# A change to a kernel

A Trainium2 kernel in raw Bass for eight cores. Each change is traced through the code before it is run; then its result is given, and at the end why.

## The inputs

From the reference program:

~~~python
D_MODEL = 1024
BATCH = 32
SEQ = 256
DEPTH = 2
DEC_BATCH = 4
DEC_SEQ = 1024
GRID_W = 64
W_MIX = D_MODEL
W_RET = 3 * D_MODEL // 8
H_RET = 6
DK_RET = W_RET // H_RET
DV_RET = W_RET // H_RET
W_SSD = 3 * D_MODEL // 8
P_SSD = 64
H_SSD = W_SSD // P_SSD
N_SSD = 128
G_SSD = 2
SSD_CONV = 4
CONV_CH = W_SSD + 2 * G_SSD * N_SSD
W_LRU = W_MIX - W_RET - W_SSD
LRU_BLOCKS = 4
LRU_BW = W_LRU // LRU_BLOCKS
LRU_CONV = 4
LRU_C = 8.0
D_FF = ((8 * D_MODEL // 3 + 127) // 128) * 128
FFN_CONV = 3
CHUNK = 64
ROPE_BASE = 10000.0
EPS = 1e-6
IN_DIM = 4 * W_RET + W_SSD + CONV_CH + H_SSD + 2 * W_LRU
F32 = jnp.float32
def setup_inputs(seed: int = 0) -> dict:
    key = jax.random.key(seed)
    ks = jax.random.split(key, 40)
    nrm = lambda k, shape, s: jax.random.normal(k, shape, F32) * s
    gain = lambda k, shape: 1.0 + nrm(k, shape, 0.02)
    g0 = 1.0 - 2.0 ** (-5.0 - jnp.arange(H_RET, dtype=F32))
    ret_base = jnp.log(g0) - jnp.log1p(-g0)
    dt0 = jnp.exp(jax.random.uniform(ks[16], (DEPTH, 2, H_SSD), F32, math.log(1e-3), math.log(1e-1)))
    u0 = jax.random.uniform(ks[26], (DEPTH, 2, W_LRU), F32, 0.9, 0.999)
    a0 = u0 ** (1.0 / LRU_C)
    return {
        "x_prompt": nrm(ks[0], (BATCH, SEQ, D_MODEL), 1.0),
        "x_sample": nrm(ks[1], (DEC_BATCH, DEC_SEQ, D_MODEL), 1.0),
        "c": nrm(ks[2], (DEC_BATCH, D_MODEL), 1.0),
        "c_ctx": nrm(ks[3], (D_MODEL,), 1.0),
        "state_ret": nrm(ks[4], (DEC_BATCH, DEPTH, 2, H_RET, DK_RET, DV_RET), 1.0),
        "state_ssd": nrm(ks[5], (DEC_BATCH, DEPTH, 2, H_SSD, N_SSD, P_SSD), 0.1),
        "state_lru": nrm(ks[6], (DEC_BATCH, DEPTH, 2, W_LRU), 0.5),
        "w_ada": nrm(ks[7], (DEPTH, D_MODEL, 6 * D_MODEL), 0.5 * D_MODEL ** -0.5),
        "b_ada": nrm(ks[8], (DEPTH, 6 * D_MODEL), 0.01),
        "norm1_g": gain(ks[9], (DEPTH, D_MODEL)),
        "norm2_g": gain(ks[10], (DEPTH, D_MODEL)),
        "w_in": nrm(ks[11], (DEPTH, D_MODEL, IN_DIM), D_MODEL ** -0.5),
        "ret_decay": ret_base + nrm(ks[12], (DEPTH, 2, H_RET), 0.1),
        "ret_norm_g": gain(ks[13], (DEPTH, W_RET)),
        "ssd_conv_w": nrm(ks[14], (DEPTH, SSD_CONV, CONV_CH), SSD_CONV ** -0.5),
        "ssd_conv_b": nrm(ks[15], (DEPTH, CONV_CH), 0.01),
        "ssd_dt_bias": dt0 + jnp.log(-jnp.expm1(-dt0)),
        "ssd_a_log": jnp.log(jax.random.uniform(ks[17], (DEPTH, 2, H_SSD), F32, 1.0, 16.0)),
        "ssd_d": gain(ks[18], (DEPTH, H_SSD)),
        "ssd_norm_g": gain(ks[19], (DEPTH, W_SSD)),
        "lru_conv_w": nrm(ks[20], (DEPTH, LRU_CONV, W_LRU), LRU_CONV ** -0.5),
        "lru_conv_b": nrm(ks[21], (DEPTH, W_LRU), 0.01),
        "lru_w_a": nrm(ks[22], (DEPTH, 2, LRU_BLOCKS, LRU_BW, LRU_BW), LRU_BW ** -0.5),
        "lru_b_a": nrm(ks[23], (DEPTH, 2, W_LRU), 0.01),
        "lru_w_x": nrm(ks[24], (DEPTH, 2, LRU_BLOCKS, LRU_BW, LRU_BW), LRU_BW ** -0.5),
        "lru_b_x": nrm(ks[25], (DEPTH, 2, W_LRU), 0.01),
        "lru_lambda": jnp.log(a0) - jnp.log1p(-a0),
        "w_out": nrm(ks[27], (DEPTH, W_MIX, D_MODEL), W_MIX ** -0.5),
        "ffn_w_up": nrm(ks[28], (DEPTH, D_MODEL, 2 * D_FF), D_MODEL ** -0.5),
        "ffn_conv_w": nrm(ks[29], (DEPTH, FFN_CONV, 2 * D_FF), FFN_CONV ** -0.5),
        "ffn_conv_b": nrm(ks[30], (DEPTH, 2 * D_FF), 0.01),
        "ffn_w_down": nrm(ks[31], (DEPTH, D_FF, D_MODEL), D_FF ** -0.5),
        "final_norm_g": gain(ks[32], (D_MODEL,)),
    }
~~~

## The kernel

This version passes the check below. Parts that the changes do not touch are left out, as marked.

~~~python
import numpy as np
from contextlib import ExitStack
import concourse.bass as bass
import concourse.mybir as mybir
from concourse.bass_utils import run_bass_kernel_spmd
F32 = mybir.dt.float32
BF16 = mybir.dt.bfloat16
AF = mybir.ActivationFunctionType
ALU = mybir.AluOpType
AX = mybir.AxisListType
D = 1024
L = 2
NSEG = 6
SEGT = 256
T = NSEG * SEGT
NT = T // 128
W_RET = 384
W_SSD = 384
N_SSD = 128
CONV_CH = 896
W_LRU = 256
D_FF = 2816
IN_DIM = 3334
EPS = 1e-6
EXTRA = 204768
GROUPS = ((0, 4), (4, 2))
PK_N1, PK_N2, PK_BADA, PK_RNG, PK_SNG = 0, 8, 16, 64, 67
PK_SCW, PK_SCB, PK_LCW, PK_LCB, PK_LBA, PK_LBX, PK_LLAM = 70, 98, 105, 113, 115, 119, 123
PK_FCW, PK_FCB, PK_RDEC, PK_DTB, PK_ALOG, PK_SSDD = 128, 260, 304, 322, 334, 346
NPK = 352
CT_P, CT_N, CT_I, CT_E, NCT = 0, 384, 768, 1280, 1284
def piece_list():
    pl = []
    for i in range(12):
        pl.append((("ada", i), "w_ada", i * 512, 512, D))
    for pi, nm in enumerate(("q", "k", "v", "g")):
        pl.append(((nm,), "w_in", pi * 384, 384, D))
    pl.append((("z",), "w_in", 1536, 384, D))
    pl.append((("dt",), "w_in", 2816, 6, D))
    pl.append((("xbc", 0), "w_in", 1920, 512, D))
    pl.append((("xbc", 1), "w_in", 2432, 384, D))
    pl.append((("lru",), "w_in", 2822, 512, D))
    for fc in range(8):
        pl.append((("out", fc), "w_out", fc * 128, 128, D))
    for pi in range(6):
        nfc = 4 if pi < 5 else 2
        pl.append((("upv", pi), "ffn_w_up", pi * 512, nfc * 128, D))
        pl.append((("upg", pi), "ffn_w_up", D_FF + pi * 512, nfc * 128, D))
    for fc in range(8):
        pl.append((("dn", fc), "ffn_w_down", fc * 128, 128, D_FF))
    return pl
def piece_offsets():
    offs, o = {}, 0
    for (name, srcn, col0, ncols, K) in piece_list():
        offs[name] = (o, K // 128, ncols)
        o += (K // 128) * ncols
    return offs, o
class Marks:
    def __init__(self, nc, stack, known):
        self.nc, self.stack, self.known = nc, stack, known
        self.sems, self.count, self.value = {}, {}, {}
    def sem(self, name):
        if name not in self.sems:
            self.sems[name] = self.stack.enter_context(self.nc.semaphore(name))
            self.count[name] = 0
        return self.sems[name]
    def tick(self, name, *key, by=1):
        sem = self.sem(name)
        self.count[name] += by
        assert (name, key) not in self.value, (name, key)
        self.value[name, key] = self.count[name]
        return sem, by
    def note(self, name, *key):
        self.sem(name)
        self.value[name, key] = self.count[name]
    def at(self, name, *key):
        return self.sem(name), (self.known[name, key] if self.known else 1)
class Lane:
    def __init__(self, e):
        self.e, self.met = e, {}
    def wait_ge(self, sem, value):
        if value > self.met.get(id(sem), 0):
            self.met[id(sem)] = value
            self.e.wait_ge(sem, value)
class Arena:
    def __init__(self, nc, base=16512, limit=229344):
        self.nc, self.base, self.top, self.limit, self.n, self.peak = nc, base, base, limit, 0, base
    def alloc(self, name, shape, dt):
        nbytes = int(np.prod(shape[1:])) * (4 if dt == F32 else 2)
        off = (self.top + 31) // 32 * 32
        assert off + nbytes <= self.limit, f"SBUF overflow allocating {name}: {off + nbytes}"
        self.top = off + nbytes
        self.peak = max(self.peak, self.top)
        self.n += 1
        return self.nc.alloc_sbuf_tensor_at(f"{name}_{self.n}", list(shape), dt, offset=off)
    def mark(self):
        return self.top
    def release(self, m):
        self.top = m
def bc(ap, shape):
    return ap.to_broadcast(list(shape))
class Obj:
    pass
def emit(known):
    nc = bass.Bass("TRN2", target_bir_lowering=False)
    din = lambda name, shape: nc.dram_tensor(name, list(shape), F32, kind="ExternalInput").ap()
    dout = lambda name, shape: nc.dram_tensor(name, list(shape), F32, kind="ExternalOutput").ap()
# ... lines 108 to 119 left out
    POFF, WTOT = piece_offsets()
# ... lines 121 to 125 left out
    with ExitStack() as st:
        M = Marks(nc, st, known)
        at, tick = M.at, M.tick
        AR = Arena(nc)
        pd = [st.enter_context(nc.psum_tensor(f"psd{i}", [128, 1024], F32)) for i in range(4)]
# ... lines 131 to 155 left out
        NSLOT = 3
        wbuf = [AR.alloc(f"wbuf{i}", [128, 4096], BF16) for i in range(NSLOT)]
        here = AR.mark()
        AR.release(EXTRA)
        wbuf += [AR.alloc(f"wbuf{NSLOT + i}", [128, 4096], BF16) for i in range(3)]
        AR.release(here)
        TRI = [cmat[:, 0, :], cmat[:, 1, :]]
        STRICT = [cmat[:, 2, :], cmat[:, 3, :]]
        ONESF = cmat[:, 4, :]
# ... lines 165 to 168 left out
        def layout(nseg):
            B = Obj()
# ... lines 171 to 180 left out
            R = Obj()
# ... lines 182 to 210 left out
            U = Obj()
# ... lines 212 to 219 left out
            U.lst = AR.alloc("lst", [128, nseg, 4], F32)
            B.lru = U
            AR.release(mixer)
            Z = Obj()
            Z.SZ = AR.alloc("SZtok", [128, nch, 384], BF16)
            Z.BCT = AR.alloc("BCT", [128, 4, ntok], BF16)
            Z.XS = AR.alloc("XStok", [128, nch, 384], BF16)
            Z.Bt = AR.alloc("Btok", [128, nch, 256], BF16)
            Z.dt = AR.alloc("dtT", [128, 2, nch, 6], F32)
            Z.la = AR.alloc("laT", [128, 2, nch, 6], F32)
            Z.sm = AR.alloc("smT", [128, 3, 2, nch, 6], F32)
            Z.dte = AR.alloc("dte", [128, 2, nch, 6], F32)
            Z.S0 = AR.alloc("S0s", [128, 2, 384], F32)
            proj = AR.mark()
            Z.ca = [AR.alloc(f"cacc{i}", [128, 2, 256], F32) for i in range(4)]
            Z.xsb = [AR.alloc(f"xsb{i}", [128, 512], BF16) for i in range(2)]
            AR.release(proj)
            Z.X = AR.alloc("X", [128, 2, 6, 128], F32)
            Z.W = [AR.alloc(f"Wd{i}", [128, 2, 384], F32) for i in range(2)]
            Z.Sm = AR.alloc("Sm", [128, 2, 2, 128], F32)
            Z.A = [AR.alloc(f"As{i}", [128, 2, 6, 128], BF16) for i in range(2)]
            Z.V = [AR.alloc(f"V{i}", [128, 2, 384], BF16) for i in range(2)]
            Z.S = [AR.alloc(f"Sst{i}", [128, 2, 384], F32) for i in range(3)]
            Z.Vs = [AR.alloc(f"Vss{i}", [128, 2, 384], BF16) for i in range(2)]
            Z.t = [AR.alloc(f"ti{i}", [128, 2, 384], F32) for i in range(1)]
            Z.un = [AR.alloc(f"unb{i}", [128, 384], BF16) for i in range(2)]
            Z.ss = AR.alloc("ss", [128, 2], F32)
            Z.jk = AR.alloc("junk", [128, 384], BF16)
            AR.release(top)
            Z.Sbf = AR.alloc("Sbfs", [128, nch, 2, 384], BF16)
            B.ssd = Z
            AR.release(top)
            B.h2T = AR.alloc("h2T", [128, 8, nseg, 258], BF16)
            B.actT = AR.alloc("actT", [128, 22, ntok], BF16)
            proj = AR.mark()
            B.n2 = (AR.alloc("sq", [128, 8, 512], BF16), AR.alloc("rstd2", [128, nseg // 2, 512], F32), AR.alloc("tmpx", [128, 4, 512], F32))
            AR.release(proj)
            B.uacc = [AR.alloc(f"uacc{i}", [128, 2, 256], F32) for i in range(8)]
            return B
        bufs = [layout(nseg) for (_, nseg) in GROUPS]
        AR.release(top)
        fin = (AR.alloc("sq", [128, 8, 512], BF16), AR.alloc("rstd", [128, 512], F32))
        yo = AR.alloc("yo", [128, 2, 512], F32)
        ADA = {(0, 0): dict(q=(4,), k=(5,), v=(6, 7), s=(8, 9, 10, 11)), (0, 1): dict(q=(0,), k=(1,), v=(2, 3), s=(4, 5)),
               (1, 0): dict(q=(6,), k=(7,), v=(8, 9), s=(10, 11)), (1, 1): dict(q=(), k=(), v=(), s=())}
        order = [(0, 0, ("ada", i)) for i in range(4)]
        for l in range(L):
            for g in range(2):
                la = 1 if (l, g) == (0, 1) else l
                for n in ("q", "k", "v", "g"):
                    order += [(l, g, (n,))] + [(la, 0, ("ada", i)) for i in ADA[l, g].get(n, ())]
                order += [(la, 0, ("ada", i)) for i in ADA[l, g]["s"]]
                order += [(l, g, (n,)) for n in ("lru", "dt", "z")]
                order += [(l, g, ("xbc", 0)), (l, g, ("xbc", 1))]
                order += [(l, g, ("out", fc)) for fc in range(8)]
                for pi in range(6):
                    order += [(l, g, ("upv", pi)), (l, g, ("upg", pi))]
                order += [(l, g, ("dn", fc)) for fc in range(8)]
        place = {k: i for i, k in enumerate(order)}
        slot_of, before = [], []
        free = {s: -1 for s in range(6)}
        for i, (l, g, name) in enumerate(order):
            wide = place[l, 0, ("out", 2)] <= i < (place[1, 0, ("q",)] if l == 0 else len(order))
            s = min((s for s in free if wide or s < NSLOT), key=lambda s: free[s])
            slot_of.append(s)
            before.append(free[s])
            free[s] = i
        USER = dict(ada="pe_ada", q="pe_rp", k="pe_rp", v="pe_rp", g="pe_rp", z="pe_sz", dt="pe_sdt", xbc="pe_sx",
                    lru="pe_lg", out="pe_out", upv="pe_up", upg="pe_up", dn="pe_dn")
        def wview(i):
            _, nk, ncols = POFF[order[i][2]]
            return bass.AP(wbuf[slot_of[i]], 0, [[4096, 128], [ncols, nk], [1, ncols]])
        def load_upto(q, e, l, g, name):
            for i in range(load_upto.n, place[l, g, name] + 1):
                pl, _, pname = order[i]
                s, j = slot_of[i], before[i]
                if j >= 0:
                    q.wait_ge(*at(USER[order[j][2][0]], "piece", j))
                if s >= NSLOT and (j < 0 or j < place[pl, 0, ("out", 0)]):
                    for other in ("pe", "act", "dve"):
                        q.wait_ge(*at(f"end_{other}", pl, 0, "ssdscan"))
                    for o in OUTS:
                        q.wait_ge(*at(o, "end", pl, 0, "ssdscan"))
                off, nk, ncols = POFF[pname]
                e.dma_start(out=wbuf[s][:, 0:nk * ncols], in_=wpk_d[pl][:, off:off + nk * ncols]).then_inc(*tick(f"w{s}", i, by=16))
            load_upto.n = max(load_upto.n, place[l, g, name] + 1)
        load_upto.n = 0
        OUTS = ["out_S0", "out_S1", "out_S2", "out_lru", "out_ret"]
        def stage_end(q, e, me, *k):
            if me != "sp":
                e.drain().then_inc(*tick(f"end_{me}", *k))
            for other in ("pe", "act", "dve", "pool"):
                if other != me:
                    q.wait_ge(*at(f"end_{other}", *k))
            for o in OUTS if k[-1] in ("retscan", "ssdscan", "lru") else ():
                if me == "sp":
                    M.note(o, "end", *k)
                q.wait_ge(*at(o, "end", *k))
        def pair(t):
            return t[:].rearrange("p (a b) -> p a b", a=2)
        def chunk(h, kc, c):
            return h[:, kc, c // 2, 1 + c % 2 * 128:129 + c % 2 * 128]
        both = [(l, g, seg0, nseg) for l in range(L) for g, (seg0, nseg) in enumerate(GROUPS)]
        def sp_ret(q, e, l, g, R, seg0, nseg):
            ntok = nseg * SEGT
            if g == 0:
                for d in range(2):
                    e.dma_start(out=R.S0[:, d, :], in_=s0ret_d[l, d]).then_inc(*tick("ld_s0", l, g, "ret", d, by=16))
                for i in range(2):
                    e.dma_start(out=R.rope[i][:], in_=rope_d[i, seg0 * SEGT:seg0 * SEGT + ntok, :].rearrange("(c p) f -> p c f", p=128)).then_inc(*tick("ld_rope", l, i, by=16))
            for n in range(nseg):
                q.wait_ge(*(at("dve_rS", l, n) if g == 0 else at("act_kv", l, g, n)))
                for d in range(2):
                    s = n if d == 0 or g == 1 else nseg - 1 - n
                    e.dma_start(out=oret_d[seg0 + s, l, d], in_=R.KVs[:, s, d, :]).then_inc(*tick("out_ret", l, g, n, d, by=16))
        def sp_program(e):
            q = Lane(e)
            for l in range(L):
                e.dma_start(out=pk[:, l, :], in_=pk_d[l]).then_inc(*tick("ld_c", "pk", l, by=16))
                e.dma_start(out=s0lru[:, l, :], in_=s0lru_d[l]).then_inc(*tick("ld_c", "s0", l, by=16))
            e.dma_start(out=pkf[:], in_=pkf_d).then_inc(*tick("ld_c", "pkf", by=16))
            e.dma_start(out=flags[:], in_=flags_d).then_inc(*tick("ld_c", "flags", by=16))
            for j in range(5):
                e.dma_start(out=cmat[:, j, :], in_=cmat_d[j]).then_inc(*tick("ld_c", "cmat", j, by=16))
            for kc in range(8):
                e.dma_start(out=cTf[:, kc, :], in_=cT_d[kc * 128:(kc + 1) * 128, :]).then_inc(*tick("ld_c", "cT", kc, by=16))
            e.dma_start(out=bufs[0].ctab[:], in_=ctab_d).then_inc(*tick("ld_tab", 0, by=16))
            for g, ts_ in ((0, slice(0, 1024)), (1, slice(1024, 1536))):
                for kc in range(8):
                    e.dma_start(out=xT[:, kc, ts_], in_=xT_d[kc * 128:(kc + 1) * 128, ts_]).then_inc(*tick(f"ld_x{g}", kc, by=16))
            stage_end(q, e, "sp", "setup")
            for l, g, seg0, nseg in both:
                B, nch = bufs[g], nseg * 2
                gt0, ntok = seg0 * SEGT, nseg * SEGT
                if g == 0 and l > 0:
                    e.dma_start(out=B.ctab[:], in_=ctab_d).then_inc(*tick("ld_tab", l, by=16))
                stage_end(q, e, "sp", l, g, "start")
                stage_end(q, e, "sp", l, g, "norm1")
                sp_ret(q, e, l, g, B.ret, seg0, nseg)
                stage_end(q, e, "sp", l, g, "retscan")
                q.wait_ge(*at("dve_lst", l, g))
                e.dma_start(out=olru_d[l, :, seg0:seg0 + nseg, :], in_=B.lru.lst[:]).then_inc(*tick("out_lru", l, g, by=16))
                stage_end(q, e, "sp", l, g, "lru")
                for d in range(2):
                    e.dma_start(out=B.ssd.S0[:, d, :], in_=s0ssd_d[l, d]).then_inc(*tick("ld_s0", l, g, "ssd", d, by=16))
                stage_end(q, e, "sp", l, g, "ssdproj")
# ... lines 366 to 378 left out
        def pe_piece(q, l, g, name):
            i = place[l, g, name]
            q.wait_ge(*at(f"w{slot_of[i]}", i))
            return wview(i), i
        def pe_norm(q, e, k, sq, ntb):
            for tb in range(ntb):
                for kc in range(8):
                    q.wait_ge(*at("act_sq", *k, tb, kc))
                    if kc == 0 and tb > 0:
                        q.wait_ge(*at("act_rstd", *k, tb - 1))
                    ins = e.matmul(out=ps[1][:, :], lhsT=onesb[:], rhs=sq[:, kc, :], start=(kc == 0), stop=(kc == 7))
                    ins.then_inc(*tick("pe_sumsq", *k, tb, kc))
        def pe_ret(q, e, l, g, R, hT, nseg):
            nch, ntb = nseg * 2, nseg // 2
            K = (l, g)
            def turn(i):
                src = R.qtmp[i % 4][:] if i < nch else R.Ktok[:, i - nch, :]
                q.wait_ge(*(at("dve_rope", *K, i) if g == 0 else at("act_rp", *K, i)))
                if i >= 2:
                    q.wait_ge(*at("act_rT", *K, i - 2))
                for fc in range(3):
                    ins = e.matmul(out=ps[5 + i % 2][:, fc * 128:(fc + 1) * 128], lhsT=src[:, fc * 128:(fc + 1) * 128], rhs=identb[:], start=True, stop=True)
                ins.then_inc(*tick("pe_rT", *K, i))
            for pi, nm in enumerate(("q", "k", "v")):
# ... lines 403 to 413 left out
                M.note("pe_rp", "piece", wi)
                for piece in ADA[l, g][nm] if nm != "v" else ():
                    pe_ada(q, e, 1 if (l, g) == (0, 1) else l, piece)
            q.wait_ge(*at("dve_vc", *K, nch - 1))
            q.wait_ge(*at("act_rT", *K, 2 * nch - 1))
            for n in range(nseg):
# ... lines 420 to 428 left out
                ins.then_inc(*tick("pe_rkv", *K, n))
            for piece in ADA[l, g]["v"]:
                pe_ada(q, e, 1 if (l, g) == (0, 1) else l, piece)
            wv, wi = pe_piece(q, l, g, ("g",))
# ... lines 433 to 442 left out
            def scores(x):
                tb, fc, s2, hp = x // 12, x // 4 % 3, x // 2 % 2, x % 2
                seg = slice((2 * tb + s2) * 256, (2 * tb + s2 + 1) * 256)
                if x >= 3:
                    q.wait_ge(*at("dve_rA", *K, x - 3))
                for jb in range(2):
                    c = 2 * (2 * tb + s2) + jb
                    ins = e.matmul(out=ps[x % 3][:, jb * 256:(jb + 1) * 256], lhsT=R.KTp[:, hp, fc, c * 128:(c + 1) * 128], rhs=R.QT[:, fc, seg], start=True, stop=True)
                ins.then_inc(*tick("pe_rsc", *K, x))
            def variance(y):
                q.wait_ge(*at("act_rsq", *K, y))
                if y > 0:
                    q.wait_ge(*at("act_rln", *K, y - 1))
                e.matmul(out=ps[5], lhsT=blk64[:], rhs=R.sq[y % 2][:], start=True, stop=True).then_inc(*tick("pe_rvar", *K, y))
            scores(0)
            for x in range(12 * ntb):
# ... lines 459 to 461 left out
                if x + 1 < 12 * ntb:
                    scores(x + 1)
                late = ADA[l, g]["s"]
                if x % 5 == 4 and x // 5 < len(late):
                    pe_ada(q, e, 1 if (l, g) == (0, 1) else l, late[x // 5])
                q.wait_ge(*at("dve_rA", *K, x))
                if x % 4 == 0 and y >= 2:
                    q.wait_ge(*at("dve_ryt", *K, y - 2))
                for jb in range(2):
                    ins = e.matmul(out=oc, lhsT=R.Vp[:, 2 * s + jb, 2 * fc + hp, :], rhs=R.A[x % 3][:, jb, :], start=(hp == 0 and jb == 0), stop=(g == 1 and hp == 1 and jb == 1))
                ins.then_inc(*tick("pe_ro", *K, x))
                if hp == 1 and g == 0:
                    q.wait_ge(*at("pool_Qs", l, s))
                    q.wait_ge(*at("dve_rSbf", l, nseg - 1))
                    for d in range(2):
                        ins = e.matmul(out=oc, lhsT=R.Sbf[:, s, d, fc, :], rhs=R.Qs[s % 2][:, d, fc, :], start=False, stop=(d == 1))
                    ins.then_inc(*tick("pe_rin", l, x))
                if x % 4 == 1 and y > 0:
                    variance(y - 1)
            variance(3 * ntb - 1)
        def pe_lru(q, e, l, g, U, hT, nseg):
            ntb = nseg // 2
            K = (l, g)
            wv, wi = pe_piece(q, l, g, ("lru",))
            q.wait_ge(*at("dve_halo1", *K))
            for i in range(2 * ntb):
# ... lines 488 to 512 left out
        def pe_ssdproj(q, e, l, g, Z, hT, nseg):
            nch, ntb = nseg * 2, nseg // 2
            K = (l, g)
# ... lines 516 to 536 left out
            def turn(i):
                fc, p = divmod(i, ntb)
                q.wait_ge(*at("act_xs", *K, i))
                if i > 0:
                    q.wait_ge(*at("act_xsT", *K, i - 1))
                for c in range(4):
                    src = Z.xsb[i % 2][:, c * 128:(c + 1) * 128] if fc < 3 else Z.BCT[:, fc - 3, (4 * p + c) * 128:(4 * p + c + 1) * 128]
                    ins = e.matmul(out=ps[7][:, c * 128:(c + 1) * 128], lhsT=src, rhs=identb[:], start=True, stop=True)
                ins.then_inc(*tick("pe_xsT", *K, i))
            for x in range(7 * ntb):
                fc, p = divmod(x, ntb)
                if fc % 4 == 0 and p == 0:
                    wv, wi = pe_piece(q, l, g, ("xbc", fc // 4))
                if x >= 3:
                    q.wait_ge(*at("dve_conv", *K, x - 3))
# ... lines 552 to 556 left out
                ins.then_inc(*tick("pe_sx", *K, x))
                if fc in (3, 6) and p == ntb - 1:
                    M.note("pe_sx", "piece", wi)
                if 2 <= x < 5 * ntb + 2:
# ... lines 561 to 563 left out
        def pe_ssdscan(q, e, l, g, Z, nch):
            K = (l, g)
# ... lines 566 to 587 left out
            def turn(c):
                q.wait_ge(*at("act_un", *K, c))
                if c > 0:
                    q.wait_ge(*at("act_syc", *K, c - 1))
                for fc in range(3):
                    ins = e.matmul(out=ps[5][:, fc * 128:(fc + 1) * 128], lhsT=Z.un[c % 2][:, fc * 128:(fc + 1) * 128], rhs=identb[:], start=True, stop=True)
                ins.then_inc(*tick("pe_syT", *K, c))
            decay(0)
            for c in range(nch):
                if c + 1 < nch:
                    decay(c + 1)
                q.wait_ge(*at("act_Sbf", *K, max(c, nch - 1 - c)))
                if c > 0:
                    q.wait_ge(*at("dve_st", *K, c - 1, 0))
# ... lines 602 to 618 left out
        def pe_ada(q, e, l, piece):
            wv, wi = pe_piece(q, l, 0, ("ada", piece))
            for j4 in range(4):
                fc = piece * 4 + j4
                for kc in range(8):
                    ins = e.matmul(out=ps[7][:, fc * 2:fc * 2 + 2], lhsT=wv[:, kc, j4 * 128:(j4 + 1) * 128], rhs=scT[:, kc, :], start=(kc == 0), stop=(kc == 7))
            ins.then_inc(*tick("pe_ada", "piece", wi))
        def pe_square(q, e, l, g, i, ntb, sq):
            q.wait_ge(*at("act_sq2", l, g, i))
            e.matmul(out=ps[6 + i % ntb], lhsT=onesb[:], rhs=sq[:, i % 8, :], start=(i // ntb == 0), stop=(i // ntb == 7)).then_inc(*tick("pe_sumsq2", l, g, i))
        def pe_program(e):
# ... lines 630 to 632 left out
            for l, g, seg0, nseg in both:
                B, nch, ntb = bufs[g], nseg * 2, nseg // 2
                hT = B.hT
                if l == 0 and g == 0:
                    q.wait_ge(*at("act_scT"))
                    for piece in range(4):
# ... lines 639 to 643 left out
                stage_end(q, e, "pe", l, g, "retscan")
                pe_lru(q, e, l, g, B.lru, hT, nseg)
                stage_end(q, e, "pe", l, g, "lru")
                pe_ssdproj(q, e, l, g, B.ssd, hT, nseg)
                stage_end(q, e, "pe", l, g, "ssdproj")
# ... lines 649 to 679 left out
                for fc in range(8):
                    wv, wi = pe_piece(q, l, g, ("dn", fc))
                    for tb in range(ntb):
                        i = fc * ntb + tb
# ... lines 684 to 695 left out
        def act_norm(q, e, k, bufs3, ntb, seg0, hT, Ax, sh0):
            sq, rstd, tmpx = bufs3 if len(bufs3) == 3 else (*bufs3, None)
            for tb in range(ntb):
                t0 = (seg0 + 2 * tb) * SEGT
# ... lines 700 to 731 left out
        def B_ycT(g):
            return bufs[g].ycT
# ... lines 734 to 748 left out
        def act_ret(q, e, l, g, R, nseg):
            nch, ntb = nseg * 2, nseg // 2
            K = (l, g)
# ... lines 752 to 764 left out
            for i in range(3 * nch):
                if i >= 2 * nch or g == 1:
                    q.wait_ge(*at("pe_rp", *K, i))
                if i >= 2 * nch:
# ... lines 769 to 798 left out
        def act_lru(q, e, l, g, U, nseg):
            ntb = nseg // 2
            K = (l, g)
# ... lines 802 to 839 left out
        def act_ssdproj(q, e, l, g, Z, nseg):
            nch, ntb = nseg * 2, nseg // 2
            K = (l, g)
# ... lines 843 to 851 left out
            def turned(i):
                fc, p = divmod(i, ntb)
                dst = Z.XS[:, 4 * p:4 * p + 4, fc * 128:(fc + 1) * 128] if fc < 3 else Z.Bt[:, 4 * p:4 * p + 4, (fc - 3) * 128:(fc - 2) * 128]
                q.wait_ge(*at("pe_xsT", *K, i))
                e.activation(out=dst, in_=ps[7].rearrange("p (a b) -> p a b", a=4), func=AF.Copy).then_inc(*tick("act_xsT", *K, i))
            def gated(x):
                fc, p = divmod(x, ntb)
                q.wait_ge(*at("dve_conv", *K, x))
                if fc < 3 and x >= 2:
                    q.wait_ge(*at("pe_xsT", *K, x - 2))
                dst = Z.xsb[x % 2][:] if fc < 3 else Z.BCT[:, fc - 3, p * 512:(p + 1) * 512]
                e.activation(out=dst.rearrange("p (a b) -> p a b", a=2), in_=Z.ca[x % 4][:], func=AF.Silu).then_inc(*tick("act_xs", *K, x))
# ... lines 864 to 877 left out
        def act_ssdscan(q, e, l, g, Z, nch, seg0):
            K = (l, g)
            for n in range(nch):
# ... lines 881 to 884 left out
                for d in range(2):
                    c = n if d == 0 else nch - 1 - n
                    seg = seg0 + c // 2
                    fl = flags[:, seg:seg + 1] if d == 0 else flags[:, seg + 1:seg + 2]
                    ins = e.activation(out=Z.Sbf[:, c, d, :], in_=Z.S[n % 3][:, d, :], func=AF.Copy if n == 0 or n % 2 else AF.Identity, scale=1.0 if n == 0 or n % 2 else fl)
                ins.then_inc(*tick("act_Sbf", *K, n))
            def weights(c):
                q.wait_ge(*at("pe_sE", *K, c))
                if c >= 2:
                    q.wait_ge(*at("dve_As", *K, c - 2))
                e.activation(out=Z.W[c % 2][:], in_=pair(pd[0])[:, :, 0:384], func=AF.Exp).then_inc(*tick("act_W", *K, c))
            def out(c):
                q.wait_ge(*at("pe_syT", *K, c))
                for fc in range(3):
                    ins = e.activation(out=B_ycT(g)[:, 3 + fc, c * 128:(c + 1) * 128], in_=ps[5][:, fc * 128:(fc + 1) * 128], func=AF.Copy, scale=pk[:, l, PK_SNG + fc:PK_SNG + fc + 1])
                ins.then_inc(*tick("act_syc", *K, c))
# ... lines 901 to 920 left out
        def act_program(e):
# ... lines 922 to 929 left out
            q.wait_ge(*at("act_set", 1))
            e.activation(out=tmp4[:], in_=tmp4[:], func=AF.Ln, bias=1.0).then_inc(*tick("act_set", "lru"))
            stage_end(q, e, "act", "setup")
            q.wait_ge(*at("dve_eps"))
            for l, g, seg0, nseg in both:
# ... lines 935 to 944 left out
                stage_end(q, e, "act", l, g, "retscan")
                act_lru(q, e, l, g, B.lru, nseg)
                stage_end(q, e, "act", l, g, "lru")
                act_ssdproj(q, e, l, g, B.ssd, nseg)
                stage_end(q, e, "act", l, g, "ssdproj")
# ... lines 950 to 968 left out
        def dve_norm(q, e, k, bufs3, ntb, seg0):
            for tb in range(ntb):
                t0 = (seg0 + 2 * tb) * SEGT
                q.wait_ge(*at("act_rstd", *k, tb))
                for kc in range(8):
                    if kc >= 4 or tb > 0:
                        q.wait_ge(*at("act_h", *k, *((tb, kc - 4) if kc >= 4 else (tb - 1, kc + 4))))
                    e.tensor_tensor(out=bufs3[2][:, kc % 4, :], in0=xT[:, kc, t0:t0 + 512], in1=bufs3[1][:] if k[2] == 1 else bufs3[1][:, tb, :], op=ALU.mult).then_inc(*tick("dve_tmpx", *k, tb, kc))
        def dve_mod(q, e, l, p0, p1):
            c = slice(p0 * 4, p1 * 4)
            q.wait_ge(*at("pe_ada", "piece", place[l, 0, ("ada", p1 - 1)]))
            e.tensor_tensor(out=modT[:, l, c, :], in0=ps[7][:, p0 * 8:p1 * 8].rearrange("p (a b) -> p a b", b=2), in1=bc(pk[:, l, PK_BADA + p0 * 4:PK_BADA + p1 * 4].unsqueeze(2), [128, (p1 - p0) * 4, 2]), op=ALU.add).then_inc(*tick("dve_ada", l, p0))
            q.wait_ge(*at("dve_ada", l, p0))
            for Ax, sc0, ng in ((A1, 8, PK_N1), (A2, 32, PK_N2)):
                if p0 * 4 < sc0 + 8 <= p1 * 4:
                    e.tensor_scalar(out=Ax[:, l], in0=modT[:, l, sc0:sc0 + 8, :], scalar1=1.0, scalar2=None, op0=ALU.add).then_inc(*tick("dve_ada", l, "s", sc0))
                    q.wait_ge(*at("dve_ada", l, "s", sc0))
                    e.tensor_tensor(out=Ax[:, l], in0=Ax[:, l], in1=bc(pk[:, l, ng:ng + 8].unsqueeze(2), [128, 8, 2]), op=ALU.mult).then_inc(*tick("dve_mod", l, sc0))
# ... lines 987 to 1006 left out
        def dve_ret(q, e, l, g, B, seg0, nseg):
            R = B.ret
            nch, ntb = nseg * 2, nseg // 2
            K = (l, g)
# ... lines 1011 to 1069 left out
            def normed(y):
                tb, fc = y // 3, y % 3
                t = slice(tb * 512, (tb + 1) * 512)
                yt = R.rstd[y % 2]
                q.wait_ge(*at("act_rrs", *K, y))
                e.scalar_tensor_tensor(out=yt[:], in0=ps[3 + y % 2], scalar=pk[:, l, PK_RNG + fc:PK_RNG + fc + 1], in1=yt[:], op0=ALU.mult, op1=ALU.mult).then_inc(*tick("dve_ryt", *K, y))
                q.wait_ge(*at("dve_ryt", *K, y))
                e.tensor_tensor(out=B.ycT[:, fc, t], in0=yt[:], in1=R.SG[:, fc, t], op=ALU.mult).then_inc(*tick("dve_ry", *K, y))
            for x in range(12 * ntb):
# ... lines 1079 to 1082 left out
                e.tensor_tensor(out=R.A[x % 3][:], in0=ps[x % 3].rearrange("p (a b) -> p a b", a=2), in1=bass.AP(rmask, h * 384 + 128, [[6 * 384, 128], [-128, 2], [1, 256]]), op=ALU.mult).then_inc(*tick("dve_rA", *K, x))
                if x % 4 == 3 and x > 3:
                    normed(x // 4 - 1)
            normed(3 * ntb - 1)
# ... lines 1087 to 1092 left out
        def dve_halo(q, e, h, l, g, seg0, nseg, right, name, done):
            lk8 = flags[:, seg0 + 1:seg0 + nseg].unsqueeze(1)
            q.wait_ge(*done)
            e.tensor_tensor(out=h[:, :, 1:nseg, 0], in0=h[:, :, 0:nseg - 1, 256], in1=bc(lk8, [128, 8, nseg - 1]), op=ALU.mult)
            for r in range(right):
                ins = e.tensor_tensor(out=h[:, :, 0:nseg - 1, 257 + r], in0=h[:, :, 1:nseg, 1 + r], in1=bc(lk8, [128, 8, nseg - 1]), op=ALU.mult)
            ins.then_inc(*tick(name, l, g))
        def dve_lru(q, e, l, g, B, seg0, nseg):
            U = B.lru
            ntb, ntok = nseg // 2, nseg * SEGT
            K = (l, g)
# ... lines 1104 to 1156 left out
        def dve_ssdproj(q, e, l, g, Z, seg0, nseg):
            nch, ntb = nseg * 2, nseg // 2
            K = (l, g)
# ... lines 1160 to 1177 left out
        def dve_ssdscan(q, e, l, g, Z, seg0, nseg):
            nch = nseg * 2
            K = (l, g)
# ... lines 1181 to 1184 left out
            for n in range(nch):
                old, new = Z.S[n % 3], Z.S[(n + 1) % 3]
                q.wait_ge(*at("dve_S", *K, n - 1, "new"))
                if n >= 2:
                    q.wait_ge(*at("act_Sbf", *K, n - 2))
                if n >= 3 and n % 2 == 0:
                    q.wait_ge(*at(f"out_S{(n + 1) % 3}", *K, n - 3, 1))
                cd = bass.AP(Z.sm, (4 * nch + n) * 6, [[36 * nch, 128], [(2 * nch - 1 - 2 * n) * 6, 2], [1, 6], [0, 64]])
# ... lines 1193 to 1226 left out
        def dve_residual(q, e, l, g, seg0, ntb, prod, done, bank, col0):
            for fc in range(8):
                for tb in range(ntb):
                    i = fc * ntb + tb
                    q.wait_ge(*at(prod, l, g, i))
                    ts_ = slice((seg0 + 2 * tb) * SEGT, (seg0 + 2 * tb + 2) * SEGT)
                    e.scalar_tensor_tensor(out=xT[:, fc, ts_], in0=bank(i)[:, :], scalar=modT[:, l, col0 + fc, g:g + 1], in1=xT[:, fc, ts_], op0=ALU.mult, op1=ALU.add).then_inc(*tick(done, l, g, i))
        def dve_program(e):
# ... lines 1235 to 1243 left out
            q.wait_ge(*at("act_set", "ssd"))
            e.tensor_scalar_mul(out=ssdA[:], in0=ssdA[:], scalar1=-1.0)
            q.wait_ge(*at("act_set", "lru"))
            e.tensor_scalar_mul(out=lruh[:, :, 8:12], in0=tmp4[:], scalar1=-4.0)
            e.tensor_scalar_mul(out=lruh[:, :, 0:8], in0=pk[:, :, PK_LBA:PK_LBA + 8], scalar1=0.5).then_inc(*tick("dve_setup"))
            stage_end(q, e, "dve", "setup")
            q.wait_ge(*at("ld_c", "cT", 7))
            for l, g, seg0, nseg in both:
                B, nch, ntb, ntok = bufs[g], nseg * 2, nseg // 2, nseg * SEGT
                if g == 0:
                    dve_tables(q, e, l)
                if l == 0 and g == 0:
                    dve_mod(q, e, 0, 0, 4)
                stage_end(q, e, "dve", l, g, "start")
                for edge, s in ((0, 0), (257, nseg - 1), (258, nseg - 1)):
                    e.memset(ap=B.hT[:, :, s, edge:edge + 1], constant=0.0)
                dve_norm(q, e, (l, g, 1), B.n1, ntb, seg0)
                dve_halo(q, e, B.hT, l, g, seg0, nseg, 2, "dve_halo1", at("act_h", l, g, 1, ntb - 1, 7))
                stage_end(q, e, "dve", l, g, "norm1")
                dve_ret(q, e, l, g, B, seg0, nseg)
                stage_end(q, e, "dve", l, g, "retscan")
                dve_lru(q, e, l, g, B, seg0, nseg)
                stage_end(q, e, "dve", l, g, "lru")
                dve_ssdproj(q, e, l, g, B.ssd, seg0, nseg)
                stage_end(q, e, "dve", l, g, "ssdproj")
                dve_ssdscan(q, e, l, g, B.ssd, seg0, nseg)
                stage_end(q, e, "dve", l, g, "ssdscan")
                dve_residual(q, e, l, g, seg0, ntb, "pe_out", "dve_res1", lambda i: ps[1 + i % 5], 16)
                for edge in (0, 257):
                    e.memset(ap=B.h2T[:, :, 0 if edge == 0 else nseg - 1, edge:edge + 1], constant=0.0)
                dve_norm(q, e, (l, g, 2), B.n2, ntb, seg0)
                dve_halo(q, e, B.h2T, l, g, seg0, nseg, 1, "dve_halo2", at("act_h", l, g, 2, ntb - 1, 7))
                def dve_gate(i):
                    q.wait_ge(*at("act_silu", l, g, i))
                    q.wait_ge(*at("dve_up", l, g, 2 * i))
                    e.tensor_tensor(out=B.actT[:, i // ntb, (i % ntb) * 512:(i % ntb + 1) * 512].rearrange("p (a b) -> p a b", a=2), in0=B.uacc[(2 * i + 1) % 8][:], in1=B.uacc[2 * i % 8][:], op=ALU.mult).then_inc(*tick("dve_actT", l, g, i))
                for fc in range(22):
                    for p in range(ntb):
                        i = fc * ntb + p
                        for vg in range(2):
                            u = 2 * i + vg
                            ua, u3 = B.uacc[u % 8], pair(pd[u % 3])
                            wc = PK_FCW + (vg * 22 + fc) * 3
                            q.wait_ge(*at("act_utap", l, g, u))
                            e.scalar_tensor_tensor(out=ua[:], in0=u3[:, :, 0:256], scalar=pk[:, l, wc:wc + 1], in1=ua[:], op0=ALU.mult, op1=ALU.add).then_inc(*tick("dve_up_t", l, g, u))
                            q.wait_ge(*at("dve_up_t", l, g, u))
                            e.scalar_tensor_tensor(out=ua[:], in0=u3[:, :, 2:258], scalar=pk[:, l, wc + 2:wc + 3], in1=ua[:], op0=ALU.mult, op1=ALU.add).then_inc(*tick("dve_up", l, g, u))
                        if i > 0:
                            dve_gate(i - 1)
                dve_gate(22 * ntb - 1)
                dve_residual(q, e, l, g, seg0, ntb, "pe_dn", "dve_res2", lambda i: ps[i % 7], 40)
                stage_end(q, e, "dve", l, g, "ffn")
            rstd = fin[1]
            for tb in range(3):
                q.wait_ge(*at("act_rstd", "f", 0, 0, tb))
                for kc in range(8):
                    if kc >= 2 or tb > 0:
                        q.wait_ge(*at(f"yout{kc % 2}", *((tb, kc - 2) if kc >= 2 else (tb - 1, kc + 6))))
                    e.scalar_tensor_tensor(out=yo[:, kc % 2, :], in0=xT[:, kc, tb * 512:(tb + 1) * 512], scalar=pkf[:, kc:kc + 1], in1=rstd[:], op0=ALU.mult, op1=ALU.mult).then_inc(*tick("dve_yo", tb, kc))
        def load_late(q, e, l, g, n):
            for i in ADA[l, g]["s"][0:n]:
                load_upto(q, e, 1 if (l, g) == (0, 1) else l, 0, ("ada", i))
        def pool_ret(q, e, l, g, R, nseg):
            nch = nseg * 2
            K = (l, g)
            e.memset(ap=R.KTp[:], constant=0.0)
            e.memset(ap=R.Vp[:], constant=0.0)
            if g == 0:
                e.memset(ap=R.Sbf[:], constant=0.0)
            e.drain().then_inc(*tick("pool_zero", *K))
            load_upto(q, e, l, g, ("v",))
            q.wait_ge(*at("act_tab", l, "end"))
            for c in range(nch):
                q.wait_ge(*at("act_rp", *K, 2 * nch + c))
                if c >= 4:
                    q.wait_ge(*at("pe_rkv", *K, c // 2 - 2))
                for d in range(2):
                    ins = e.tensor_tensor(out=R.Vs[:, c % 4, d, :].rearrange("p (a b) -> p a b", a=6), in0=R.Vtok[:, c, :].rearrange("p (a b) -> p a b", a=6), in1=bc(rend[:, d, c % 2, :].unsqueeze(2), [128, 6, 64]), op=ALU.mult)
                ins.then_inc(*tick("pool_Vs", *K, c))
            load_upto(q, e, l, g, ("g",))
            if g == 0:
                q.wait_ge(*at("act_rT", *K, 2 * nch - 1))
                q.wait_ge(*at("act_tab", l, "dec"))
                for s in range(nseg):
                    if s >= 2:
                        q.wait_ge(*at("pe_rin", l, 12 * ((s - 2) // 2) + 4 * 2 + 2 * (s % 2) + 1))
                    for d in range(2):
                        ins = e.tensor_tensor(out=R.Qs[s % 2][:, d, :, :], in0=R.QT[:, :, s * 256:(s + 1) * 256], in1=rdec[:, d, :, :], op=ALU.mult)
                    ins.then_inc(*tick("pool_Qs", l, s))
                    if s == 1:
                        load_late(q, e, l, g, 2)
            load_late(q, e, l, g, 4)
        def pool_ssdscan(q, e, l, g, Z, nch):
            K = (l, g)
            six = lambda a: a.rearrange("p (a b) -> p a b", a=6)
            q.wait_ge(*at("dve_dte", *K))
            for n in range(nch):
                if n >= 2:
                    q.wait_ge(*at("pe_skv", *K, n - 2))
                for d in range(2):
                    c = n if d == 0 else nch - 1 - n
                    ins = e.tensor_tensor(out=six(Z.Vs[n % 2][:, d, :]), in0=six(Z.XS[:, c, :]), in1=bc(Z.dte[:, d, c, :].unsqueeze(2), [128, 6, 64]), op=ALU.mult)
                ins.then_inc(*tick("pool_Vss", *K, n))
            for c in range(nch):
                if c > 0:
                    q.wait_ge(*at("pe_sE", *K, c - 1))
                for d in range(2):
                    ins = e.tensor_tensor(out=Z.X[:, d, :, :], in0=bc(TRI[d].unsqueeze(1), [128, 6, 128]), in1=bc(Z.la[:, d, c, :].unsqueeze(2), [128, 6, 128]), op=ALU.mult)
                ins.then_inc(*tick("pool_X", *K, c))
                if c >= 2:
                    q.wait_ge(*at("pe_so", *K, c - 2))
                for d in range(2):
                    ins = e.tensor_tensor(out=six(Z.V[c % 2][:, d, :]), in0=six(Z.XS[:, c, :]), in1=bc(Z.dt[:, d, c, :].unsqueeze(2), [128, 6, 64]), op=ALU.mult)
                ins.then_inc(*tick("pool_V", *K, c))
        def pool_program(e):
            q = Lane(e)
            for l in range(L):
                for j in range(8):
                    e.dma_start(out=lruw[:, l * 8 + j, :], in_=lruw_d[l, j]).then_inc(*tick("ld_pool", "lruw", l, j, by=16))
            e.dma_start(out=identb[:], in_=cmat_d[5]).then_inc(*tick("ld_pool", "identb", by=16))
            e.dma_start(out=onesb[:], in_=cmat_d[4]).then_inc(*tick("ld_pool", "onesb", by=16))
            load_upto(q, e, 0, 0, ("ada", 2))
            stage_end(q, e, "pool", "setup")
            q.wait_ge(*at("ld_c", "cT", 7))
            for l, g, seg0, nseg in both:
                B, nch = bufs[g], nseg * 2
                load_upto(q, e, l, g, ("k",))
                stage_end(q, e, "pool", l, g, "start")
                stage_end(q, e, "pool", l, g, "norm1")
                pool_ret(q, e, l, g, B.ret, nseg)
                stage_end(q, e, "pool", l, g, "retscan")
                load_upto(q, e, l, g, ("z",))
                stage_end(q, e, "pool", l, g, "lru")
                load_upto(q, e, l, g, ("out", 1))
                stage_end(q, e, "pool", l, g, "ssdproj")
                pool_ssdscan(q, e, l, g, B.ssd, nch)
                stage_end(q, e, "pool", l, g, "ssdscan")
                load_upto(q, e, l, g, ("out", 7))
                load_upto(q, e, l, g, ("dn", 7))
                stage_end(q, e, "pool", l, g, "ffn")
        with nc.Block() as block:
            block.tensor(pe_program)
            block.scalar(act_program)
            block.vector(dve_program)
            block.gpsimd(pool_program)
            block.sync(sp_program)
    return nc, M
def build_program():
    _, counted = emit({})
    return emit(counted.value)[0]
def core_segments(core):
    if core < 4:
        return [("s", core, i) for i in range(4)] + [("p", 2 * core, 0), ("p", 2 * core + 1, 0)]
    b0 = 8 + 6 * (core - 4)
    return [("p", b0 + i, 0) for i in range(6)]
def _rep(v):
    return np.broadcast_to(np.asarray(v, np.float32).reshape(1, -1), (128, np.asarray(v).size))
def _fm(v, nchunk):
    return np.asarray(v, np.float32).reshape(nchunk, 128).T
def make_consts():
    j = np.arange(128)
    tri_f = (j[:, None] <= j[None, :]).astype(np.float32)
    tri_b = (j[:, None] >= j[None, :]).astype(np.float32)
    strict_f = (j[:, None] > j[None, :]).astype(np.float32)
    strict_b = (j[:, None] < j[None, :]).astype(np.float32)
    ones = np.ones((128, 128), np.float32)
    ident = np.eye(128, dtype=np.float32)
    return np.stack([tri_f, tri_b, strict_f, strict_b, ones, ident])
def make_positions():
    p, y = np.arange(128)[:, None], np.arange(384)[None, :]
    i = np.arange(256)
    ct = np.zeros((128, NCT), np.float32)
    ct[:, CT_P:CT_P + 384] = np.maximum(y - 128 - p, 0)
    ct[:, CT_N:CT_N + 384] = np.maximum(p + 128 - y, 0)
    ct[:, CT_I:CT_I + 256], ct[:, CT_I + 256:CT_I + 512] = i + 1, 256 - i
    for jb in range(2):
        ct[:, CT_E + jb] = 255 - (jb * 128 + p[:, 0])
        ct[:, CT_E + 2 + jb] = jb * 128 + p[:, 0]
    return ct
def make_rope_tables():
    half = 16
    freqs = (np.float32(10000.0) ** (-np.arange(half, dtype=np.float32) / np.float32(half))).astype(np.float32)
    rows = np.repeat(np.arange(16), 64).astype(np.float32)
    cols = np.tile(np.arange(64), 16).astype(np.float32)
    cos = np.zeros((1024, 2, 2, 16), np.float32)
    sin = np.zeros((1024, 2, 2, 16), np.float32)
    for rc, pos in enumerate((rows, cols)):
        ang = (pos[:, None] * freqs[None, :]).astype(np.float32)
        c, s = np.cos(ang).astype(np.float32), np.sin(ang).astype(np.float32)
        cos[:, rc, 0], cos[:, rc, 1] = c, c
        sin[:, rc, 0], sin[:, rc, 1] = -s, s
    return cos.reshape(1024, 64), sin.reshape(1024, 64)
def prep_inputs(inp):
    f32 = lambda a: np.ascontiguousarray(np.asarray(a, np.float32))
    shared = {"cmat": make_consts(), "ctab": make_positions()}
    offs, wtot = piece_offsets()
    wpk = np.empty((L, 128, wtot), np.float32)
    for l in range(L):
# ... lines 1442 to 1491 left out
    for core in range(8):
# ... lines 1493 to 1525 left out
        m.update({"xT": np.ascontiguousarray(x.T), "cT": cT, "flags": flags, "s0_ret": s0_ret,
                  "s0_ssd": s0_ssd, "s0_lru": s0_lru, "rope": rope})
        per_core.append(m)
    return per_core
_PROG = {}
def kernel(**inputs):
# ... lines 1532 to 1535 left out
    B, SQ = 32, 256
# ... lines 1537 to 1556 left out
~~~

## The check

Each version is built for the chip and then run in the instruction-level simulator with its race detector on. The run must end, and the outputs must be finite and agree with the reference within bounds. A version can fail by a data race, a semaphore race, a deadlock, NaN or inf, wrong values, a read of memory that it has not written, or a refusal by the build. The simulator fills memory that was never written with NaN and refuses most reads of bytes that still belong to an earlier tile.

## Change 1, to the kernel above

~~~diff
--- before.py
+++ after.py
@@ -282,28 +282,29 @@
             wide = place[l, 0, ("out", 2)] <= i < (place[1, 0, ("q",)] if l == 0 else len(order))
             s = min((s for s in free if wide or s < NSLOT), key=lambda s: free[s])
             slot_of.append(s)
-            before.append(free[s])
+            before.append(free[s] if s < NSLOT else max(free[s], place[l, 0, ("xbc", 1)]))
             free[s] = i
         USER = dict(ada="pe_ada", q="pe_rp", k="pe_rp", v="pe_rp", g="pe_rp", z="pe_sz", dt="pe_sdt", xbc="pe_sx",
                     lru="pe_lg", out="pe_out", upv="pe_up", upg="pe_up", dn="pe_dn")
         def wview(i):
             _, nk, ncols = POFF[order[i][2]]
             return bass.AP(wbuf[slot_of[i]], 0, [[4096, 128], [ncols, nk], [1, ncols]])
-        def load_upto(q, e, l, g, name):
-            for i in range(load_upto.n, place[l, g, name] + 1):
+        def load_free(q, e, upto):
+            while load_free.n < len(order) and before[load_free.n] <= upto:
+                i = load_free.n
                 pl, _, pname = order[i]
                 s, j = slot_of[i], before[i]
                 if j >= 0:
                     q.wait_ge(*at(USER[order[j][2][0]], "piece", j))
-                if s >= NSLOT and (j < 0 or j < place[pl, 0, ("out", 0)]):
+                if s >= NSLOT and j == place[pl, 0, ("xbc", 1)]:
                     for other in ("pe", "act", "dve"):
                         q.wait_ge(*at(f"end_{other}", pl, 0, "ssdscan"))
                     for o in OUTS:
                         q.wait_ge(*at(o, "end", pl, 0, "ssdscan"))
                 off, nk, ncols = POFF[pname]
                 e.dma_start(out=wbuf[s][:, 0:nk * ncols], in_=wpk_d[pl][:, off:off + nk * ncols]).then_inc(*tick(f"w{s}", i, by=16))
-            load_upto.n = max(load_upto.n, place[l, g, name] + 1)
-        load_upto.n = 0
+                load_free.n += 1
+        load_free.n = 0
         OUTS = ["out_S0", "out_S1", "out_S2", "out_lru", "out_ret"]
         def stage_end(q, e, me, *k):
             if me != "sp":
@@ -1300,9 +1301,6 @@
                     if kc >= 2 or tb > 0:
                         q.wait_ge(*at(f"yout{kc % 2}", *((tb, kc - 2) if kc >= 2 else (tb - 1, kc + 6))))
                     e.scalar_tensor_tensor(out=yo[:, kc % 2, :], in0=xT[:, kc, tb * 512:(tb + 1) * 512], scalar=pkf[:, kc:kc + 1], in1=rstd[:], op0=ALU.mult, op1=ALU.mult).then_inc(*tick("dve_yo", tb, kc))
-        def load_late(q, e, l, g, n):
-            for i in ADA[l, g]["s"][0:n]:
-                load_upto(q, e, 1 if (l, g) == (0, 1) else l, 0, ("ada", i))
         def pool_ret(q, e, l, g, R, nseg):
             nch = nseg * 2
             K = (l, g)
@@ -1311,7 +1309,7 @@
             if g == 0:
                 e.memset(ap=R.Sbf[:], constant=0.0)
             e.drain().then_inc(*tick("pool_zero", *K))
-            load_upto(q, e, l, g, ("v",))
+            load_free(q, e, place[l, g, ("v",)] - 1)
             q.wait_ge(*at("act_tab", l, "end"))
             for c in range(nch):
                 q.wait_ge(*at("act_rp", *K, 2 * nch + c))
@@ -1320,7 +1318,7 @@
                 for d in range(2):
                     ins = e.tensor_tensor(out=R.Vs[:, c % 4, d, :].rearrange("p (a b) -> p a b", a=6), in0=R.Vtok[:, c, :].rearrange("p (a b) -> p a b", a=6), in1=bc(rend[:, d, c % 2, :].unsqueeze(2), [128, 6, 64]), op=ALU.mult)
                 ins.then_inc(*tick("pool_Vs", *K, c))
-            load_upto(q, e, l, g, ("g",))
+            load_free(q, e, place[l, g, ("v",)])
             if g == 0:
                 q.wait_ge(*at("act_rT", *K, 2 * nch - 1))
                 q.wait_ge(*at("act_tab", l, "dec"))
@@ -1331,8 +1329,8 @@
                         ins = e.tensor_tensor(out=R.Qs[s % 2][:, d, :, :], in0=R.QT[:, :, s * 256:(s + 1) * 256], in1=rdec[:, d, :, :], op=ALU.mult)
                     ins.then_inc(*tick("pool_Qs", l, s))
                     if s == 1:
-                        load_late(q, e, l, g, 2)
-            load_late(q, e, l, g, 4)
+                        load_free(q, e, place[l, g, ("g",)])
+            load_free(q, e, place[l, g, ("lru",)] - 1)
         def pool_ssdscan(q, e, l, g, Z, nch):
             K = (l, g)
             six = lambda a: a.rearrange("p (a b) -> p a b", a=6)
@@ -1362,24 +1360,23 @@
                     e.dma_start(out=lruw[:, l * 8 + j, :], in_=lruw_d[l, j]).then_inc(*tick("ld_pool", "lruw", l, j, by=16))
             e.dma_start(out=identb[:], in_=cmat_d[5]).then_inc(*tick("ld_pool", "identb", by=16))
             e.dma_start(out=onesb[:], in_=cmat_d[4]).then_inc(*tick("ld_pool", "onesb", by=16))
-            load_upto(q, e, 0, 0, ("ada", 2))
+            load_free(q, e, -1)
             stage_end(q, e, "pool", "setup")
             q.wait_ge(*at("ld_c", "cT", 7))
             for l, g, seg0, nseg in both:
                 B, nch = bufs[g], nseg * 2
-                load_upto(q, e, l, g, ("k",))
+                load_free(q, e, place[l, g, ("q",)] - 1)
                 stage_end(q, e, "pool", l, g, "start")
                 stage_end(q, e, "pool", l, g, "norm1")
                 pool_ret(q, e, l, g, B.ret, nseg)
                 stage_end(q, e, "pool", l, g, "retscan")
-                load_upto(q, e, l, g, ("z",))
+                load_free(q, e, place[l, g, ("lru",)])
                 stage_end(q, e, "pool", l, g, "lru")
-                load_upto(q, e, l, g, ("out", 1))
+                load_free(q, e, place[l, g, ("xbc", 0)])
                 stage_end(q, e, "pool", l, g, "ssdproj")
                 pool_ssdscan(q, e, l, g, B.ssd, nch)
                 stage_end(q, e, "pool", l, g, "ssdscan")
-                load_upto(q, e, l, g, ("out", 7))
-                load_upto(q, e, l, g, ("dn", 7))
+                load_free(q, e, place[l, g, ("dn", 7)])
                 stage_end(q, e, "pool", l, g, "ffn")
         with nc.Block() as block:
             block.tensor(pe_program)
~~~

### Trace

1. Hunks in order.
 - `before`: slots 3 to 5 now record `max(free[s], place[l, 0, ("xbc", 1)])`.
 - `load_upto` becomes `load_free(q, e, upto)`: it issues weight loads in `order` while `before[n] <= upto`. The guard on slots 3 to 5 becomes `j == place[pl, 0, ("xbc", 1)]`. Touches `wbuf`, `w0`..`w5` and the piece semaphores.
 - `load_late` is removed.
 - `pool_ret`: four load points altered, one of them inside the `Qs` loop.
 - `pool_program`: setup, start, lru, ssdproj and ffn load points altered.
 No shape, PSUM bank or arena allocation changes.

2. Numbering of `order`.
 - (0,0): ada0-3 = 0-3, q 4, ada4 5, k 6, ada5 7, v 8, ada6-7 9-10, g 11, ada8-11 12-15, lru 16, dt 17, z 18, xbc 19-20, out 21-28, up 29-40, dn 41-48.
 - (0,1): q 49, ada 50, k 51, ada 52, v 53, ada 54-55, g 56, ada 57-58, lru 59, dt 60, z 61, xbc 62-63, out 64-71, up 72-83, dn 84-91.
 - (1,0): q 92, ada 93, k 94, ada 95, v 96, ada 97-98, g 99, ada 100-101, lru 102, dt 103, z 104, xbc 105-106, out 107-114, up 115-126, dn 127-134.
 - (1,1): q, k, v, g 135-138, lru 139, dt 140, z 141, xbc 142-143, out 144-151, then up and dn to 171.

3. Slots and `before`.
 - 0-22 rotate over three slots, so `before` is i-3 (-1 for 0-2). 23, 24, 25 take slots 3, 4, 5 with `before` 20. 26 takes slot 2 with 20; then i-6 up to 49 (43).
 - In (0,1) the layer-1 ada pieces are not wide, since `place[1, 0, ("out", 2)]` = 109 exceeds them. `before` for 50-66 runs 44, 45, 46, 47, 50, 51, 48, 52, 54, 49, 53, 55, 56, 57, 58, 59, 60; from 67 it is i-6.
 - 92, 93, 94 get 87, 88, 91; then i-3 to 108. 109, 110, 111 take slots 4, 5, 3, last used by 86, 89, 90, and the max lifts them to 106. From 112 it is i-6.

4. Can the guard on the extra slots miss a first use? The region above `EXTRA` is shared with the group-0 scan buffers. The old test caught `j < 0` or j below `("out", 0)`; the new test must catch 23-25 and 109-111. Those carry j = 20 and 106, equal to `place[pl, 0, ("xbc", 1)]`, so all six wait on `end_pe`, `end_act`, `end_dve` and every `OUTS` end of that layer's scan. Pieces 26 and 112 also have j = 20 and 106 but sit in slots below `NSLOT`. The old waits on users 86, 89, 90 are lost for 109-111; PE consumed those pieces a layer earlier, and `end_pe` of (1, 0, "ssdscan") is a drain after them in its stream. No gap here.

5. Setup and start of (0,0). `load_free(-1)` issues 0, 1, 2. `load_free(3)` issues 3, 4, 5, 6, waiting on ada 0-3; PE computes these before its start stage end, and load 3 precedes the wait on piece 3. The same seven as before.

6. `pool_ret` (0,0), first point: `load_free(7)` issues 7, 8, 9, 10. New here are the waits on k (6) and ada5 (7) before Pool reaches its `Vs` loop. Could PE need `Vs` to finish ada5? The next Pool instruction waits `act_rp` at 2*nch, which comes from the v projection, and PE runs v after `pe_ada` for "k". Pool therefore already waited on a later event, and `pool_zero` has ticked. No cycle can be added. `load_free(8)` issues 11 once v is done.

7. Inside the `Qs` loop at `s == 1`: `load_free(11)` issues 12, 13, 14; the last now waits for g (11). Is g on PE held by `Qs`? At s = 2 the kernel waits `pe_rin` at x = 9, after g in PE order, so the g wait is implied by one that already existed; `Qs` 0 and 1 have ticked. PE takes ada8 at x = 4, ada9 at 9, ada10 at 14, ada11 at 19. Pieces 12 and 13 are issued before Pool waits for x = 9; x = 11 for s = 3 needs nothing more.

8. `load_free(15)` issues 15, 16, 17, 18. Load 15 waits on ada8; load 18 waits on ada11 at x = 19, whose weights are load 15, issued earlier. All four `Qs` exist, so PE reaches 19. That settles the retention part for this group.

9. After retscan `load_free(16)` issues 19, waiting on `pe_lg` of lru, loaded already; PE finishes it before its own stage end asks for `end_pool`. `load_free(19)` issues 20, 21, 22: xbc1 waits on dt, out0 on z, out1 on xbc0, PE's consumption order. 23 stops at 20, so no extra slot is written before the scan. Pool's own scan writes precede its stage-end drain.

10. ffn of (0,0): `load_free(48)` issues 23 through 53. 53 waits on dn6 (47). PE's stage needs no Pool work between, and every load precedes its consumer. 54 (`before` 50) stops the loop.

11. (0,1), where `before` is not monotone: `load_free(48)` adds nothing; q to v are already loaded. `load_free(52)` issues 54, 55, 56, 57, waiting on 50, 51, 48, 52, all ahead of v on PE. `load_free(53)` stops at 58 (54), and g is 56, already issued. Does that starve ada 58? `load_free(58)` follows the `Vs` loop and issues 58 to 65; 58 waits on ada 54, which follows `pe_rkv` and needs only the finished `Vs`. 64 and 65 wait on 58 (x = 9 of 12) and lru?

12. Correction to step 11: 65 has `before` 59, above 58, so that call ends at 64; `load_free(59)` then issues 65 in the lru stage. Pieces 59, 60, 62 enter slots 5, 3, 4 during retention; these slots already held q, v, g there, so no new address is live beside group-1 buffers. `load_free(62)` issues 66-68, and `load_free(91)` issues 69 to 94, 94 waiting on dn7.

13. (1,0): the calls end at 94, 98, 99, 102, 104, 105, 108, then 140. ada 100 and 101 are issued at `s == 1`, before x = 4 and 9. 92-94 occupy slots 0-2 only, so nothing enters the scan region ahead of `end_*`. (1,1): 140, 142, 143, 144, 145, 148, 171; all 172 are issued.

14. Semaphore race on `w{s}`? Each reload waits for the slot's user, and PE waited that `w` value first through `pe_piece`. One load per slot is in flight, in line with the Trainium skill's DMA page and its warning about two DMAs on one semaphore. PE ticks ride matmuls, which that skill's TensorE page says complete in program order.

15. Parts of `pe_ret`, `act_ret`, `pe_lru` and `pe_ssdproj` are left out. No fault was met. The riskiest new access is the load of 109-111 into slots 3 to 5 over scan buffers, closed by `if s >= NSLOT and j == place[pl, 0, ("xbc", 1)]`; the riskiest new wait, g at `s == 1`, is implied by the existing `pe_rin` wait. The forecast is a pass.

Verdict before the run: it passes the check (chance of passing: 92 in 100).

### Result

The version passed the check. It also gave the right result on a Trainium2 chip.

## Why change 1 passed

A near version deadlocked:

~~~text
DeadlockException: Deadlock detected!
simulate(): machine quiescent with 5 timeline(s) still parked — deadlock:
  Core 0: PL waits for PE, PE waits for PL.
  Core 0: PL is stuck at I-19313 (EventSemaphore, just after kernel.py:305): end_pe (Sem100) is 6 and must be >= 7. PE I-2216 (Drain, just after kernel.py:594) would add 1, but comes 357 instructions after I-1859, where PE is stuck; 22 more instructions would add to it.
[cut]
~~~

From that version to this one:

~~~diff
--- before.py
+++ after.py
@@ -283,5 +283,5 @@
             s = min((s for s in free if wide or s < NSLOT), key=lambda s: free[s])
             slot_of.append(s)
-            before.append(free[s])
+            before.append(free[s] if s < NSLOT else max(free[s], place[l, 0, ("xbc", 1)]))
             free[s] = i
         USER = dict(ada="pe_ada", q="pe_rp", k="pe_rp", v="pe_rp", g="pe_rp", z="pe_sz", dt="pe_sdt", xbc="pe_sx",
@@ -297,5 +297,5 @@
                 if j >= 0:
                     q.wait_ge(*at(USER[order[j][2][0]], "piece", j))
-                if s >= NSLOT and (j < 0 or j < place[pl, 0, ("out", 0)]):
+                if s >= NSLOT and j == place[pl, 0, ("xbc", 1)]:
                     for other in ("pe", "act", "dve"):
                         q.wait_ge(*at(f"end_{other}", pl, 0, "ssdscan"))
~~~

The easiest place to break is the first load into slots 3 to 5. That load waits for the end of the scan, and Pool must not meet the wait before it has finished its own part in "ssdproj" and "ssdscan".

In the near version `before.append(free[s])` gives pieces 23 to 25 the value -1. `load_free` then no longer stops there. The call `load_free(q, e, place[l, g, ("xbc", 0)])`, with bound 19, issues 20 to 22 and goes straight on to 23. Its guard waits `end_pe` of (0, 0, "ssdscan").

The message fits: `end_pe` is 6 and must be 7. The stages setup, start, norm1, retscan, lru and ssdproj make six, and ssdscan is the seventh. PE has drained for "ssdproj", and the message has it wait for Pool: in that stage end this is the wait on `end_pool`, which Pool would tick only after the load.

Here `max(free[s], place[l, 0, ("xbc", 1)])` gives 23 to 25 the value 20, above 19. The loop stops, Pool ticks "ssdproj", runs its scan and issues them in the ffn call.

Layer 1 would have met the same thing: 109 carried 86, below the bound 105, and now carries 106 (not run). The changed guard still adds the scan-end waits for exactly six pieces, 23 to 25 and 109 to 111. The rule comes from the code; the message confirms the wait.

The trace in hindsight. The forecast was right. Step 9 decided it: "23 stops at 20"; step 13 holds 109 back likewise. The trace drew only memory safety from this and never said that an earlier guard wait would deadlock Pool with PE. Step 15 credits the guard rather than the `max`.

Step 6, "The next Pool instruction waits `act_rp`": `act_tab` is waited first.

Step 11, "issues 58 to 65": 58 to 64, as step 12 corrects.

Step 14, "Each reload waits for the slot's user": 109 to 111 wait on piece 106, not on 86, 89 and 90, as step 4 itself says.

Steps 9 and 10 rest partly on left-out PE lines. The pass settles the doubts about added waits in retention for this build.

To carry over. When loads are issued in order up to a bound on what they replace, check that an entry which also waits for a stage end carries a bound no call reaches before the issuing engine has finished that stage; a first use marked -1 passes every bound.
